# A change to a kernel

A Trainium2 kernel in Tile for eight cores. Each change is traced through the code before it is run; then its result is given, and at the end why.

## The inputs

From the reference program:

~~~python
D_MODEL = 1024
BATCH = 1
SEQ = 4096
DEPTH = 1
MIX_WIDTH = D_MODEL
A_WIDTH = MIX_WIDTH // 2
A_HEADS = 4
A_HEAD_DIM = A_WIDTH // A_HEADS
CHUNK = 128
CONV_K = 5
B_WIDTH = MIX_WIDTH - A_WIDTH
B_HEAD_DIM = 64
B_Q_HEADS = B_WIDTH // B_HEAD_DIM
B_KV_HEADS = 2
Q_PER_KV = B_Q_HEADS // B_KV_HEADS
WINDOW = 128
BLOCK = 128
N_BUCKETS = 32
MAX_DISTANCE = 128
EPS = 1e-6
NEG_INF = -1e30
IN_COLS = (2 * A_WIDTH + A_WIDTH + A_WIDTH + A_WIDTH + 4 * A_HEADS
           + B_WIDTH + 2 * B_KV_HEADS * B_HEAD_DIM + B_WIDTH)
kernel_name = 'hybrid_mlstm_swa_parallel_heads'
_drawn_inputs = setup_float32
def setup_float32(seed: int = 0) -> dict:
    key = jax.random.key(0)
    ks = jax.random.split(key, 12)
    f32 = jnp.float32
    x = jax.random.normal(ks[0], (BATCH, SEQ, D_MODEL), f32)
    norm_w = 1.0 + 0.02 * jax.random.normal(ks[1], (DEPTH, D_MODEL), f32)
    w_in = jax.random.normal(ks[2], (DEPTH, D_MODEL, IN_COLS), f32) * (D_MODEL ** -0.5)
    conv_w = jax.random.normal(ks[3], (DEPTH, CONV_K, 2 * A_WIDTH), f32) * (CONV_K ** -0.5)
    conv_b = 0.02 * jax.random.normal(ks[4], (DEPTH, 2 * A_WIDTH), f32)
    ig_b = 0.1 * jax.random.normal(ks[5], (DEPTH, 2 * A_HEADS), f32)
    fg_b = (jnp.tile(jnp.linspace(3.0, 6.0, A_HEADS, dtype=f32), 2)[None, :]
            + 0.1 * jax.random.normal(ks[6], (DEPTH, 2 * A_HEADS), f32))
    gate_b = jnp.concatenate([ig_b, fg_b], axis=-1)
    mhn_w = 1.0 + 0.02 * jax.random.normal(ks[7], (DEPTH, A_WIDTH), f32)
    sink = 0.5 * jax.random.normal(ks[8], (DEPTH, B_Q_HEADS), f32)
    rel_bias = 0.5 * jax.random.normal(ks[9], (N_BUCKETS, B_Q_HEADS), f32)
    w_out = jax.random.normal(ks[10], (DEPTH, MIX_WIDTH, D_MODEL), f32) * (MIX_WIDTH ** -0.5)
    final_norm_w = 1.0 + 0.02 * jax.random.normal(ks[11], (D_MODEL,), f32)
    return {'x': x, 'norm_w': norm_w, 'w_in': w_in, 'conv_w': conv_w, 'conv_b': conv_b,
            'gate_b': gate_b, 'mhn_w': mhn_w, 'sink': sink, 'rel_bias': rel_bias,
            'w_out': w_out, 'final_norm_w': final_norm_w}
def setup_float32(seed=0):
    import zlib
    import numpy as np
    out = dict(_drawn_inputs(seed))
    spreads = {}
    factors = {'norm_w': 3.337,
     'conv_b': 46.183,
     'mhn_w': 23.536,
     'sink': 64.0,
     'rel_bias': 3.081,
     'final_norm_w': 8.004}
    for name, (base, spread) in spreads.items():
        noise = np.random.default_rng([zlib.crc32(name.encode()), seed]).standard_normal(out[name].shape)
        drawn = base * np.exp(spread * noise) if base else spread * noise
        out[name] = jnp.asarray(drawn.astype(out[name].dtype))
    for name, factor in factors.items():
        out[name] = (out[name] * factor).astype(out[name].dtype)
    return out
def setup_inputs():
    return {k: jnp.asarray(v).astype(jnp.bfloat16) for k, v in setup_float32(0).items()}
~~~

## The kernel

This version passes the check below.

~~~python
import math
import ml_dtypes
import numpy as np
import concourse.bass as bass
import concourse.tile as tile
from concourse import mybir
from concourse.kernels.custom_comms.mesh import (
    tile_mesh_allgather_device,
    tile_mesh_alltoall_device,
)
F32 = mybir.dt.float32
BF = mybir.dt.bfloat16
AF = mybir.ActivationFunctionType
ALU = mybir.AluOpType
AX = mybir.AxisListType
GROUPS = [list(range(8))]
NEG = -1e30
EPS = 1e-6
LN2 = math.log(2.0)
LN_SCALE = -0.5 * math.log(128.0)
DBG = None
def input_shard_spec():
    return {}
def _bucket(rel):
    n = abs(rel)
    ret = 16 if rel > 0 else 0
    if n < 8:
        return ret + n
    starts = [8, 12, 16, 23, 32, 46, 64, 91]
    return ret + 7 + sum(1 for s in starts if n >= s)
def _consts():
    bf = np.zeros((128, 128 + 512 + 512 + 512 + 128), np.float32)
    bf[0, 1664:1792] = 1.0
    bf[64, 1664:1792] = 1.0
    bf[:, 0:128] = np.eye(128)
    s = np.arange(128)[:, None]
    t = np.arange(128)[None, :]
    bf[:, 128:640] = np.tile(np.where(s <= t, 0.0, NEG), (1, 4))
    bf[:, 640:1152] = np.tile(np.where(s >= t, 0.0, NEG), (1, 4))
    for d in range(512):
        rel = d - 255
        if d < 511 and abs(rel) <= 128:
            bf[_bucket(rel), 1152 + d] = 1.0
        else:
            bf[32, 1152 + d] = NEG
    f = np.zeros((128, 160), np.float32)
    f[:, 0:128] = np.eye(128)
    for p in range(128):
        half, q, r = p // 64, (p % 64) // 32, p % 32
        if r < 12:
            rep, h = r // 4, r % 4
            f[p, 128 + q * 4 + h] = 1.0
            if half == 0 and rep == 0:
                f[p, 136 + q * 4 + h] = 1.0
            f[p, 144] = -1.0 if rep >= 1 else 0.0
            f[p, 145] = -1.0 if rep >= 2 else 0.0
            f[p, 146 + (half * 8 + q * 4 + h) % 14] = 0.0
    g = np.zeros((128, 16), np.float32)
    for p in range(128):
        half, q, r = p // 64, (p % 64) // 32, p % 32
        if r < 12:
            g[p, half * 8 + q * 4 + r % 4] = 1.0
    f = np.concatenate([f[:, :146], g], axis=1)
    core = np.zeros((8, 128, 16), np.float32)
    for c in range(8):
        core[c, :, 0] = 1.0 if c > 0 else 0.0
        core[c, :, 1] = 1.0 if c < 7 else 0.0
        core[c, :, 2] = 0.0 if c > 0 else NEG
        core[c, :, 3] = 0.0 if c < 7 else NEG
        core[c, 0:32, 4 + c] = 1.0
        core[c, 32:64, 4 + 7 - c] = 1.0
        core[c, (c // 4) * 32 + c % 4, 12] = 1.0
        core[c, :, 13] = 1.0 if c < 4 else 0.0
        core[c, :, 14] = 0.0 if c < 4 else 1.0
    return bf.astype(ml_dtypes.bfloat16), f, core
def kernel(tc, ins, outs):
    nc = tc.nc
    cbf_np, cf_np, core_np = _consts()
    cbf_d = nc.inline_tensor(cbf_np, name="cbf")
    cf_d = nc.inline_tensor(cf_np, name="cf")
    core_d = nc.inline_tensor(core_np, name="corec")
    x = ins["x"][0]
    w_in = ins["w_in"][0]
    w_out = ins["w_out"][0]
    out = outs[0][0]
    import contextlib
    ET = mybir.EngineType
    es = contextlib.ExitStack()
    with es:
        cp = es.enter_context(tc.tile_pool(name="const", bufs=1, side="left"))
        pp = es.enter_context(tc.psum_pool(name="ps", bufs=1))
        dp = es.enter_context(tc.tile_pool(name="dr", bufs=1, space=bass.MemoryType.DRAM))
        e2s = contextlib.ExitStack()
        e2 = e2s.enter_context(tc.tile_pool(name="e2", bufs=1, side="left"))
        early = contextlib.ExitStack()
        ep = early.enter_context(tc.tile_pool(name="early", bufs=1, side="right"))
        es.enter_context(tc.manual_schedule(engines={ET.PE, ET.Activation, ET.DVE, ET.Pool}))
        NB = {"M": 4, "A": 2, "T": 1, "V": 1}
        def bank(shape, dt=F32, tag="M"):
            return pp.tile(shape, dt, tag=tag, name="bank" + tag, bufs=NB[tag])
        def dbg(name, ap):
            if DBG is None:
                return
            d = nc.dram_tensor(name, list(ap.shape), ap.dtype)
            nc.sync.dma_start(out=d[...], in_=ap)
            DBG[name] = 1
        clock = [0.0]
        def mm(out, lhsT, rhs, **kw):
            n = 1
            for d in rhs.shape[1:]:
                n *= d
            clock[0] += max(n, 56) / 1950.0
            return nc.tensor.matmul(out, lhsT, rhs, **kw)
        def tr(out, in_, idn):
            clock[0] += 0.066
            return nc.tensor.transpose(out, in_, idn)
        act = nc.scalar.activation
        vec = nc.vector
        flags = set()
        def need(flag):
            while flag not in flags:
                yield None
        def until(t):
            while clock[0] < t:
                yield None
        def run(streams, optional=()):
            st = [[g, tot, 0.0, False] for g, tot in streams]
            op = [[g, tot, 0.0, True] for g, tot in optional]
            while st:
                progressed = False
                for e in sorted(st + op, key=lambda e: e[2] / e[1]):
                    try:
                        c = next(e[0])
                    except StopIteration:
                        (op if e[3] else st).remove(e)
                        progressed = True
                        break
                    if c is not None:
                        e[2] += c
                        progressed = True
                        break
                if not progressed:
                    clock[0] += 0.5
        pid = nc.sync.partition_id()
        xs = cp.tile([128, 6, 1024], BF, name="xs")
        for i in range(4):
            nc.sync.dma_start(out=xs[:, 1 + i, :], in_=x[bass.ds(pid * 512 + i * 128, 128), :])
        cbf = cp.tile([128, 1792], BF, name="cbf_s")
        cf = cp.tile([128, 162], F32, name="cf_s")
        pc = cp.tile([128, 16], F32, name="pc_s")
        prow = ep.tile([128, 128], BF, name="prow")
        nc.vector.memset(prow[:], 0.0)
        gb = cp.tile([128, 16], BF, name="gb")
        sinkb = cp.tile([128, 8], BF, name="sinkb")
        rb = cp.tile([64, 8], BF, name="rb")
        vec.memset(rb[:], 0.0)
        vec.memset(rb[32:33, :], 1.0)
        mhnb = cp.tile([128, 512], BF, name="mhnb")
        fnwb = cp.tile([128, 1024], BF, name="fnwb")
        nc.scalar.dma_start(out=cbf[:, 0:128], in_=cbf_d[:, 0:128])
        warm = cp.tile([128, 1], F32, name="warm")
        vec.memset(warm[:], 1.0)
        act(out=warm[:], in_=warm[:], func=AF.Exp)
        nc.gpsimd.dma_start(out=prow[0:40, :], in_=ins["conv_w"][0].rearrange("j (c p) -> (j c) p", p=128))
        nc.gpsimd.dma_start(out=prow[40:48, :], in_=ins["conv_b"][0].rearrange("(c p) -> c p", p=128))
        nc.gpsimd.dma_start(out=prow[48:56, :], in_=ins["norm_w"][0].rearrange("(c p) -> c p", p=128))
        nc.gpsimd.dma_start(out=rb[0:32, :], in_=ins["rel_bias"][:, :])
        def wload(c0, name="w", pool=e2, n=512, bufs=4):
            t = pool.tile([128, 8, n], BF, name=name, bufs=bufs)
            nc.sync.dma_start(out=t[:], in_=w_in[:, c0:c0 + n].rearrange("(k p) c -> p k c", p=128))
            return t
        wv = wload(1024)
        nc.sync.dma_start(out=cbf[:, 1152:1792], in_=cbf_d[:, 1152:1792])
        nc.sync.dma_start(out=cf[:], in_=cf_d[:, :])
        nc.sync.dma_start(out=pc[:], in_=core_d[bass.ds(pid, 1), :, :].rearrange("a p k -> (a p) k"))
        wg = wload(2560, "wg", ep, 16, 1)
        nc.sync.dma_start(out=xs[:, 0, :], in_=x[bass.ds((pid * 512 + 3968) % 4096, 128), :])
        nc.sync.dma_start(out=xs[:, 5, :], in_=x[bass.ds((pid * 512 + 512) % 4096, 128), :])
        nc.sync.dma_start(out=gb[:], in_=ins["gate_b"][0:1, :].to_broadcast([128, 16]))
        nc.sync.dma_start(out=sinkb[:], in_=ins["sink"][0:1, :].to_broadcast([128, 8]))
        wkvb = wload(3088, "wkvb", e2, 256, 1)
        wqb = wload(2576)
        ident = cbf[:, 0:128]
        identf = cf[:, 0:128]
        lnsc = cp.tile([128, 3], F32, name="lnsc")
        vec.memset(lnsc[:, 0:1], LN_SCALE - LN2)
        vec.memset(lnsc[:, 1:2], LN_SCALE - 2 * LN2)
        vec.memset(lnsc[:, 2:3], -LN2)
        onesf = cp.tile([64, 128], F32, name="onesf")
        vec.memset(onesf[:], 1.0)
        mhalf = cp.tile([128, 4], F32, name="mhalf")
        vec.memset(mhalf[:], -0.5)
        WG = ep.tile([128, 8, 128], BF, name="WG")
        vec.memset(WG[:], 0.0)
        LT = cp.tile([128, 512], BF, name="LT")
        vec.memset(LT[64:128, :], 1.0)
        LTc = cp.tile([128, 4, 128], BF, name="LTc")
        vec.memset(LTc[64:128, :, :], 1.0)
        RB = cp.tile([128, 512], BF, name="RB")
        vec.memset(RB[0:64, :], 1.0)
        vaug = cp.tile([128, 4, 4, 130], BF, name="vaug")
        vec.memset(vaug[:, :, :, 128:130], 1.0)
        z1 = ep.tile([64, 2], F32, name="z1")
        vec.memset(z1[:, 0:1], 0.0)
        vec.memset(z1[:, 1:2], 1.0)
        mo = cp.tile([64, 9], F32, name="mo")
        vec.memset(mo[:], 0.0)
        pprow = bank([128, 64], BF)
        tr(pprow[:], prow[0:64, :], cbf[0:64, 0:64])
        pcol = cp.tile([128, 64], F32, name="pcol")
        vec.tensor_copy(pcol[:], pprow[:])
        prb = bank([8, 512])
        mm(prb[:], rb[:, 0:8], cbf[0:64, 1152:1664], start=True, stop=True)
        rbt = ep.tile([8, 512], BF, name="rbt")
        vec.tensor_copy(rbt[:], prb[:])
        tscr = dp.tile([8, 128, 512], BF, name="tscr")
        nc.sync.dma_start(out=tscr[:, :, :], in_=rbt[:].unsqueeze(1).to_broadcast([8, 128, 512]))
        wk = wload(512)
        Bm = cp.tile([128, 8, 384], BF, name="Bm")
        ta = tscr[:, :, :]
        nc.sync.dma_start(out=Bm[:], in_=bass.AP(ta.tensor, ta.offset + 127, [[511, 128], [65536, 8], [1, 384]]))
        wq = wload(0)
        nc.sync.dma_start(out=cbf[:, 128:1152], in_=cbf_d[:, 128:1152])
        nc.sync.dma_start(out=mhnb[:], in_=ins["mhn_w"][0:1, :].to_broadcast([128, 512]))
        nc.sync.dma_start(out=fnwb[:], in_=ins["final_norm_w"][:].unsqueeze(0).to_broadcast([128, 1024]))
        def rsqrt(dst, src, scale, eps):
            nc.gpsimd.tensor_scalar(out=dst, in0=src, scalar1=scale, scalar2=eps, op0=ALU.mult, op1=ALU.add)
            nc.gpsimd.tensor_tensor(out=dst, in0=dst, in1=mhalf[:, 0:dst.shape[1]], op=ALU.pow)
        ss = cp.tile([128, 6], F32, name="ss")
        rs = cp.tile([128, 6], F32, name="rs")
        hT = e2.tile([128, 8, 768], BF, name="hT")
        HM = 128
        hns = {}
        def norm_a(i):
            hn = ep.tile([128, 1024], BF, name="hn", bufs=4)
            hns[i] = hn
            act(out=hn[:], in_=xs[:, i, :], func=AF.Square, accum_out=ss[:, i:i + 1])
            rsqrt(rs[:, i:i + 1], ss[:, i:i + 1], 1.0 / 1024, EPS)
            if i == 0:
                vec.tensor_tensor(out=rs[:, 0:1], in0=rs[:, 0:1], in1=pc[:, 0:1], op=ALU.mult)
            if i == 5:
                vec.tensor_tensor(out=rs[:, 5:6], in0=rs[:, 5:6], in1=pc[:, 1:2], op=ALU.mult)
            vec.tensor_scalar(out=hn[:], in0=xs[:, i, :], scalar1=rs[:, i:i + 1], scalar2=None, op0=ALU.mult)
        def norm_b(i):
            pt = bank([128, 8, 128], BF, "A")
            for k in range(8):
                tr(pt[:, k, :], hns[i][:, k * 128:(k + 1) * 128], ident)
            vec.tensor_tensor(
                out=hT[:, :, i * 128:(i + 1) * 128], in0=pt[:],
                in1=pcol[:, 48:56].unsqueeze(2).to_broadcast([128, 8, 128]), op=ALU.mult)
        def vproj(c):
            pv = bank([128, 512])
            for k in range(8):
                mm(pv[:], hT[:, k, HM + c * 128:HM + (c + 1) * 128], wv[:, k, :], start=(k == 0), stop=(k == 7))
            act(out=vaug[:, c, :, 0:128], in_=pv[:].rearrange("p (h d) -> p h d", h=4), func=AF.Copy)
        norm_a(1)
        norm_a(2)
        norm_b(1)
        norm_a(3)
        norm_b(2)
        norm_a(4)
        norm_b(3)
        vproj(0)
        for half in range(2):
            for q in range(2):
                p0 = half * 64 + q * 32
                g0 = half * 8 + q * 4
                for r in range(3):
                    vec.tensor_copy(WG[:, :, p0 + r * 4:p0 + r * 4 + 4], wg[:, :, g0:g0 + 4])
        norm_b(4)
        norm_a(0)
        norm_a(5)
        gsel = cp.tile([128, 16], F32, name="gsel")
        vec.tensor_tensor(out=gsel[:], in0=gb[:], in1=cf[:, 146:162], op=ALU.mult)
        gbias = cp.tile([128, 1], F32, name="gbias")
        vec.tensor_reduce(out=gbias[:], in_=gsel[:], axis=AX.X, op=ALU.add)
        pg = bank([128, 512])
        for k in range(8):
            mm(pg[:], WG[:, k, :], hT[:, k, HM:HM + 512], start=(k == 0), stop=(k == 7))
        def rev(ap):
            return ap[:, ::-1]
        fv = ep.tile([128, 512], F32, name="fv")
        af = ep.tile([128, 512], F32, name="af")
        li = ep.tile([64, 512], F32, name="li")
        lf = ep.tile([64, 512], F32, name="lf")
        Fc = ep.tile([64, 512], F32, name="Fc")
        av = ep.tile([64, 512], F32, name="av")
        cm = ep.tile([64, 512], F32, name="cm")
        ab = cp.tile([64, 2], F32, name="ab")
        abg = cp.tile([64, 8, 2], F32, name="abg")
        def split3(outs_, v, n, tmp):
            t0 = ep.tile([64, n], BF, name="sp0" + tmp)
            e1 = ep.tile([64, n], F32, name="sp1" + tmp)
            t1 = ep.tile([64, n], BF, name="sp2" + tmp)
            c = n / 512.0
            vec.tensor_copy(t0[:], v)
            yield c
            vec.scalar_tensor_tensor(out=e1[:], in0=t0[:], scalar=cf[0:64, 144:145], in1=v, op0=ALU.mult, op1=ALU.add)
            yield c
            vec.tensor_copy(t1[:], e1[:])
            yield c
            for dst, a, b in outs_:
                vec.scalar_tensor_tensor(out=dst, in0=t1[a:b, :], scalar=cf[a:b, 145:146], in1=e1[a:b, :], op0=ALU.mult, op1=ALU.add)
                yield c
        vproj(1)
        act(out=fv[64:128, :], in_=pg[64:128, :], func=AF.Identity, bias=gbias[64:128, :])
        act(out=li[0:32, :], in_=pg[0:32, :], func=AF.Identity, bias=gbias[0:32, :])
        act(out=rev(li[32:64, :]), in_=pg[32:64, :], func=AF.Identity, bias=gbias[32:64, :])
        act(out=af[64:128, :], in_=fv[64:128, :], func=AF.Abs)
        act(out=af[64:128, :], in_=af[64:128, :], func=AF.Exp, scale=-1.0)
        act(out=af[64:128, :], in_=af[64:128, :], func=AF.Ln, bias=1.0)
        norm_b(0)
        norm_b(5)
        diag = ep.tile([128, 40, 128], BF, name="diag")
        for i in range(40):
            ii = (i % 5) * 8 + (4, 5, 6, 7, 0, 1, 2, 3)[i // 5]
            nc.gpsimd.tensor_scalar(out=diag[:, ii, :], in0=ident, scalar1=pcol[:, ii:ii + 1], scalar2=0.0, op0=ALU.mult, op1=ALU.add)
        vproj(2)
        vproj(3)
        Mx = cp.tile([64, 513], F32, name="Mx")
        Mv = Mx[:, 1:513]
        Mc = Mx[:, 0:512:128]
        Me = Mx[:, 128:513:128]
        ddb = cp.tile([128, 8], F32, name="ddb")
        dlb = cp.tile([128, 8, 8], F32, name="dlb")
        Wt = cp.tile([128, 4, 2, 4], F32, name="Wt")
        FL = cp.tile([128, 4, 2, 4], F32, name="FL")
        def gate_chain():
            vec.scalar_tensor_tensor(out=lf[0:32, :], in0=fv[64:96, :], scalar=0.0, in1=af[64:96, :], op0=ALU.min, op1=ALU.subtract)
            vec.scalar_tensor_tensor(out=rev(lf[32:64, :]), in0=fv[96:128, :], scalar=0.0, in1=af[96:128, :], op0=ALU.min, op1=ALU.subtract)
            yield 1
            vec.tensor_tensor_scan(out=Fc[:], data0=z1[:, 1:2].to_broadcast([64, 512]), data1=lf[:], initial=0.0, op0=ALU.mult, op1=ALU.add)
            yield 1
            vec.tensor_tensor(out=av[:], in0=li[:], in1=Fc[:], op=ALU.subtract)
            vec.tensor_copy(ab[:, 1:2], Fc[:, 511:512])
            yield 1
            vec.tensor_tensor_scan(out=cm[:], data0=av[:], data1=z1[:, 0:1].to_broadcast([64, 512]), initial=-3.0e38, op0=ALU.max, op1=ALU.add)
            vec.tensor_copy(ab[:, 0:1], cm[:, 511:512])
            tile_mesh_allgather_device(tc, abg[:], ab[:], "R p f -> S p R f", replica_groups=GROUPS)
            t0 = clock[0]
            yield 1
            yield from split3([(LT[0:32, :], 0, 32), (rev(LT[32:64, :]), 32, 64)], av[:], 512, "w")
            yield from until(t0 + 12)
            abo = cp.tile([64, 8, 2], F32, name="abo")
            vec.tensor_copy(abo[0:32, :, :], abg[0:32, :, :])
            vec.tensor_copy(abo[32:64, ::-1, :], abg[32:64, :, :])
            vec.tensor_tensor_scan(out=mo[:, 1:9], data0=abo[:, :, 0], data1=abo[:, :, 1], initial=0.0, op0=ALU.max, op1=ALU.add)
            mo2 = cp.tile([64, 8], F32, name="mo2")
            vec.tensor_tensor(out=mo2[:], in0=mo[:, 0:8], in1=pc[0:64, 4:12], op=ALU.mult)
            vec.tensor_reduce(out=Mx[:, 0:1], in_=mo2[:], axis=AX.X, op=ALU.add)
            vec.tensor_scalar(out=Mx[:, 1:513], in0=cm[:], scalar1=Mx[:, 0:1], scalar2=None, op0=ALU.max)
            yield 1
            dd = cp.tile([64, 8], F32, name="dd")
            vec.tensor_tensor(out=dd[:], in0=mo[:, 0:8], in1=abo[:, :, 1], op=ALU.add)
            vec.tensor_tensor(out=dd[:], in0=dd[:], in1=mo[:, 1:9], op=ALU.subtract)
            dl = cp.tile([64, 8], F32, name="dl")
            vec.tensor_tensor(out=dl[:, 0:4], in0=Mc, in1=Me, op=ALU.subtract)
            vec.tensor_scalar(out=dl[:, 4:8], in0=Mc, scalar1=-1.0, scalar2=Mx[:, 0:1], op0=ALU.mult, op1=ALU.add)
            act(out=dd[:], in_=dd[:], func=AF.Exp)
            act(out=dl[:], in_=dl[:], func=AF.Exp)
            yield 1
            TW = ep.tile([128, 512], F32, name="TW")
            for a, b in ((0, 32), (32, 64)):
                f = rev if a else (lambda t: t)
                vec.tensor_tensor(
                    out=f(TW[a:b, :]).rearrange("p (c t) -> p c t", c=4), in0=av[a:b, :].rearrange("p (c t) -> p c t", c=4),
                    in1=Me[a:b, :].unsqueeze(2).to_broadcast([32, 4, 128]), op=ALU.subtract)
                yield 1
                vec.tensor_tensor(out=f(TW[64 + a:64 + b, :]), in0=Fc[a:b, :], in1=Mv[a:b, :], op=ALU.add)
                yield 1
            vec.tensor_scalar(out=dd[:], in0=dd[:], scalar1=pc[0:64, 12:13], scalar2=None, op0=ALU.mult)
            dlm = cp.tile([64, 8, 8], F32, name="dlm")
            vec.tensor_tensor(
                out=dlm[:], in0=dl[:].unsqueeze(1).to_broadcast([64, 8, 8]),
                in1=cf[0:64, 136:144].unsqueeze(2).to_broadcast([64, 8, 8]), op=ALU.mult)
            yield 1
            ptw = bank([128, 4, 128])
            for c in range(4):
                tr(ptw[:, c, :], TW[:, c * 128:(c + 1) * 128], identf)
            pdl = bank([128, 72])
            mm(pdl[:, 0:64], onesf[:], dlm[:].rearrange("p a b -> p (a b)"), start=True, stop=True)
            mm(pdl[:, 64:72], onesf[:], dd[:], start=True, stop=True)
            pv4 = ptw[:].rearrange("p c (g r) -> p c g r", r=32)
            for q in range(2):
                act(out=Wt[:, :, q, :], in_=pv4[:, :, q, 0:4], func=AF.Exp, bias=lnsc[:, 0:1])
                act(out=FL[:, :, q, :], in_=pv4[:, :, 2 + q, 0:4], func=AF.Exp, scale=-1.0)
            vec.tensor_copy(dlb[:].rearrange("p a b -> p (a b)"), pdl[:, 0:64])
            vec.tensor_copy(ddb[:], pdl[:, 64:72])
            flags.add("weights")
            yield 2
            nM = ep.tile([64, 512], F32, name="nM")
            vec.tensor_scalar(out=nM[:], in0=Mv, scalar1=-1.0, scalar2=None, op0=ALU.mult)
            yield 1
            yield from split3([(RB[64:96, :], 0, 32), (rev(RB[96:128, :]), 32, 64)], nM[:], 512, "w")
            Mcs = cp.tile([64, 4], BF, name="Mcs")
            yield from split3([(Mcs[0:32, :], 0, 32), (rev(Mcs[32:64, :]), 32, 64)], Mc, 4, "c")
            vec.tensor_copy(LTc[0:64, :, :], Mcs[:].unsqueeze(2).to_broadcast([64, 4, 128]))
            flags.add("gates")
            yield 1
        kbT = cp.tile([128, 768], BF, name="kbT")
        vb = cp.tile([128, 6, 2, 64], BF, name="vb")
        qbT = cp.tile([128, 4, 512], BF, name="qbT")
        negt = cp.tile([128, 2, 128], BF, name="negt")
        sinkf = cp.tile([128, 8], F32, name="sinkf")
        nsink = cp.tile([128, 8], F32, name="nsink")
        def attn_proj():
            for half in range(2):
                pq = bank([128, 384])
                for k in range(8):
                    mm(pq[:], wkvb[:, k, 0:128], hT[:, k, half * 384:(half + 1) * 384], start=(k == 0), stop=(k == 7))
                act(out=kbT[:, half * 384:(half + 1) * 384], in_=pq[:], func=AF.Copy)
                yield 1.6
            for ct in range(4):
                pq = bank([128, 512])
                for k in range(8):
                    mm(pq[:], wqb[:, k, ct * 128:(ct + 1) * 128], hT[:, k, HM:HM + 512], start=(k == 0), stop=(k == 7))
                for e in range(2):
                    g, j = (2 * ct + e) // 4, (2 * ct + e) % 4
                    act(out=qbT[g * 64:(g + 1) * 64, j, :], in_=pq[e * 64:(e + 1) * 64, :], func=AF.Copy, scale=0.125)
                yield 2.1
            for i in range(6):
                pq = bank([128, 128])
                for k in range(8):
                    mm(pq[:], hT[:, k, i * 128:(i + 1) * 128], wkvb[:, k, 128:256], start=(k == 0), stop=(k == 7))
                vec.tensor_copy(vb[:, i, :, :], pq[:].rearrange("p (g d) -> p g d", g=2))
                yield 0.5
            for e in range(2):
                vec.tensor_copy(negt[:, e, :], pc[:, 2 + e:3 + e].to_broadcast([128, 128]))
            vec.tensor_scalar(out=sinkf[:], in0=sinkb[:], scalar1=LN2, scalar2=None, op0=ALU.add)
            vec.tensor_scalar(out=nsink[:], in0=sinkb[:], scalar1=-1.0, scalar2=None, op0=ALU.mult)
            yield 0.1
        chain = gate_chain()
        run([(attn_proj(), 14.2)], [(chain, 22)])
        qkT = cp.tile([128, 8, 512], BF, name="qkT")
        def conv(ct, pre):
            pcv = bank([128, 512])
            for j in range(5):
                mm(pcv[:], diag[:, j * 8 + ct, :], pre[:, j:j + 512], start=(j == 0), stop=False)
            mm(pcv[:], prow[:, :], ident[:, 40 + ct:41 + ct].to_broadcast([128, 512]), start=False, stop=True)
            th = ep.tile([128, 512], F32, name="thc", bufs=2)
            act(out=th[:], in_=pcv[:], func=AF.Tanh, scale=0.5)
            vec.scalar_tensor_tensor(out=qkT[:, ct, :], in0=th[:], scalar=1.0, in1=pcv[:], op0=ALU.add, op1=ALU.mult)
        def qk_proj():
            prev = None
            for ct in (4, 5, 6, 7, 0, 1, 2, 3):
                wt = wq if ct < 4 else wk
                w0 = (ct % 4) * 128
                pre = ep.tile([128, 516], BF, name="qkpre", bufs=3)
                for half in range(2):
                    pq = bank([128, 258])
                    for k in range(8):
                        mm(pq[:], wt[:, k, w0:w0 + 128], hT[:, k, 126 + half * 258:126 + (half + 1) * 258], start=(k == 0), stop=(k == 7))
                    act(out=pre[:, half * 258:(half + 1) * 258], in_=pq[:], func=AF.Copy)
                    yield 1.06
                if prev is not None:
                    conv(*prev)
                    if prev[0] == 7:
                        flags.add("kconv")
                    yield 1.56
                prev = (ct, pre)
            conv(*prev)
            yield 1.56
        wp = cp
        yb = cp.tile([128, 4, 512], BF, name="yb")
        def attention():
            live = {}
            blk = {}
            pts = {}
            for t in range(18):
                if t < 16:
                    b, j = t // 4, t % 4
                    if j == 0:
                        blk[b] = (wp.tile([128, 8], F32, name="nm", bufs=2), wp.tile([128, 8], F32, name="sm", bufs=2))
                    nm, sm = blk[b]
                    Ps = []
                    for g in range(2):
                        gs = slice(g * 64, (g + 1) * 64)
                        h = g * 4 + j
                        ps = bank([128, 384], F32, "A")
                        edge = b in (0, 3)
                        mm(ps[:], qbT[gs, j, b * 128:(b + 1) * 128], kbT[gs, b * 128:b * 128 + 384], start=True, stop=not edge)
                        if edge:
                            e0 = 0 if b == 0 else 256
                            mm(ps[:, e0:e0 + 128], cbf[gs, 1664:1792], negt[gs, 0 if b == 0 else 1, :], start=False, stop=True)
                        sb = wp.tile([128, 384], F32, name="sb", bufs=3)
                        vec.tensor_tensor_reduce(out=sb[:], in0=ps[:], in1=Bm[:, h, :], scale=-1.0, scalar=nsink[:, h:h + 1], op0=ALU.add, op1=ALU.min, accum_out=nm[:, h:h + 1])
                        P = wp.tile([128, 384], BF, name="P", bufs=4)
                        act(out=P[:], in_=sb[:], func=AF.Exp, bias=nm[:, h:h + 1], scale=-1.0, accum_out=sm[:, h:h + 1])
                        Ps.append(P)
                    live[t] = Ps
                yield 0.33
                if 1 <= t <= 16:
                    pT = bank([128, 2, 3, 128], BF, "T")
                    for g in range(2):
                        for kt in range(3):
                            tr(pT[:, g, kt, :], live[t - 1][g][:, kt * 128:(kt + 1) * 128], ident)
                    PTb = wp.tile([128, 2, 3, 128], BF, name="PTb", bufs=2)
                    if t % 3 == 0:
                        act(out=PTb[:], in_=pT[:], func=AF.Copy)
                    else:
                        vec.tensor_copy(PTb[:], pT[:])
                    pts[t - 1] = PTb
                yield 0.33
                if t >= 2:
                    b, j = (t - 2) // 4, (t - 2) % 4
                    if j == 0:
                        pv = bank([128, 8, 64], F32, "V")
                    for g in range(2):
                        for kt in range(3):
                            mm(pv[:, g * 4 + j, :], pts[t - 2][:, g, kt, :], vb[:, b + kt, g, :], start=(kt == 0), stop=(kt == 2))
                    if j == 3:
                        nm, sm = blk[b]
                        esk = wp.tile([128, 8], F32, name="esk", bufs=2)
                        vec.tensor_tensor(out=esk[:], in0=sinkf[:], in1=nm[:], op=ALU.add)
                        act(out=esk[:], in_=esk[:], func=AF.Exp)
                        rd = wp.tile([128, 8], F32, name="rd", bufs=2)
                        vec.scalar_tensor_tensor(out=rd[:], in0=sm[:], scalar=2.0, in1=esk[:], op0=ALU.mult, op1=ALU.add)
                        vec.reciprocal(out=rd[:], in_=rd[:])
                        vec.tensor_tensor(
                            out=yb[:, b, :].rearrange("p (h d) -> p h d", h=8), in0=pv[:],
                            in1=rd[:].unsqueeze(2).to_broadcast([128, 8, 64]), op=ALU.mult)
                        flags.add(("yb", b))
                yield 0.33
        kw = cp.tile([128, 2, 4, 4, 128], BF, name="kw")
        Lst = cp.tile([128, 8, 4, 130], BF, name="Lst")
        Cin = cp.tile([128, 8, 130], BF, name="Cin")
        Sst = cp.tile([128, 8, 130], BF, name="Sst")
        exch = []
        def states():
            vec.memset(Sst[:, :, 128:130], 0.0)
            yield from need("kconv")
            yield from need("weights")
            for hp in range(2):
                pk = bank([128, 2, 4, 128], BF)
                for hh in range(2):
                    for c in range(4):
                        tr(pk[:, hh, c, :], qkT[:, 4 + hp * 2 + hh, c * 128:(c + 1) * 128], ident)
                yield 0.5
                for hh in range(2):
                    for d in range(2):
                        h = hp * 2 + hh
                        vec.tensor_tensor(
                            out=kw[:, d, h, :, :], in0=pk[:, hh, :, :],
                            in1=Wt[:, :, d, h].unsqueeze(2).to_broadcast([128, 4, 128]), op=ALU.mult)
                    yield 0.5
            for h in range(4):
                for d in range(2):
                    hd = d * 4 + h
                    order = (0, 1, 2, 3) if d == 0 else (3, 2, 1, 0)
                    pu = [bank([128, 2, 256]) for _ in range(2)]
                    for i, c in enumerate(order):
                        mm(pu[i // 2][:, i % 2, 0:129], kw[:, d, h, c, :], vaug[:, c, h, 0:129], start=True, stop=True)
                    prev = None
                    for i, c in enumerate(order):
                        u = pu[i // 2][:, i % 2, 0:129]
                        dst = Sst[:, hd, 0:129] if i == 3 else Lst[:, hd, order[i + 1], 0:129]
                        if i == 0:
                            act(out=dst, in_=u, func=AF.Copy)
                        else:
                            vec.scalar_tensor_tensor(out=dst, in0=prev, scalar=dlb[:, hd, i:i + 1], in1=u, op0=ALU.mult, op1=ALU.add)
                        prev = dst
                    yield 0.6
            Sx = cp.tile([128, 8, 130], BF, name="Sx")
            tile_mesh_alltoall_device(tc, Sx[:], Sst[:], replica_groups=GROUPS)
            exch.append((Sx, clock[0] + 11))
            yield 0.1
        attn = attention()
        run([(qk_proj(), 29.5), (chain, 10), (states(), 12)], [(attn, 16.0)])
        early.close()
        wo = wload(1536)
        wz = wload(2048)
        wzb = wload(3344)
        wt_o = []
        for half in range(2):
            t = cp.tile([128, 8, 512], BF, name="wout%d" % half)
            nc.sync.dma_start(out=t[:], in_=w_out[:, half * 512:(half + 1) * 512].rearrange("(k p) c -> p k c", p=128))
            wt_o.append(t)
        mp = es.enter_context(tc.tile_pool(name="mid", bufs=1, side="right", reuse_waits="tile"))
        to = mp.tile([128, 4, 512], BF, name="to")
        sza = mp.tile([128, 4, 512], BF, name="sza")
        szb = mp.tile([128, 4, 512], BF, name="szb")
        PT = mp.tile([128, 8, 512], BF, name="PT")
        qsl = mp.tile([128, 8, 512], BF, name="qsl")
        def gates_out():
            vec.tensor_scalar(out=mhnb[:], in0=mhnb[:], scalar1=0.5, scalar2=None, op0=ALU.mult)
            for wt, dst in ((wo, to), (wz, sza), (wzb, szb)):
                for c in range(4):
                    pz = bank([128, 512])
                    for k in range(8):
                        mm(pz[:], hT[:, k, HM + c * 128:HM + (c + 1) * 128], wt[:, k, :], start=(k == 0), stop=(k == 7))
                    if dst is to:
                        act(out=to[:, c, :], in_=pz[:], func=AF.Tanh, scale=0.5)
                    else:
                        th = mp.tile([128, 512], F32, name="th", bufs=2)
                        act(out=th[:], in_=pz[:], func=AF.Tanh, scale=0.5)
                        vec.scalar_tensor_tensor(out=dst[:, c, :], in0=th[:], scalar=1.0, in1=pz[:], op0=ALU.add, op1=ALU.mult)
                        if dst is sza:
                            nc.gpsimd.tensor_tensor(out=sza[:, c, :], in0=sza[:, c, :], in1=mhnb[:], op=ALU.mult)
                    yield 2.1
        def scan():
            Sx, t0 = exch[0]
            yield from until(t0)
            G = mp.tile([128, 9, 130], F32, name="G")
            vec.memset(G[:, 0, :], 0.0)
            vec.tensor_scalar(out=G[:, 1:9, :], in0=Sx[:], scalar1=pc[:, 13:14], scalar2=None, op0=ALU.mult)
            vec.scalar_tensor_tensor(out=G[:, 1:9, :], in0=Sx[:, ::-1, :], scalar=pc[:, 14:15], in1=G[:, 1:9, :], op0=ALU.mult, op1=ALU.add)
            yield 1
            for i in range(7):
                vec.scalar_tensor_tensor(out=G[:, i + 1, :], in0=G[:, i, :], scalar=ddb[:, i:i + 1], in1=G[:, i + 1, :], op0=ALU.mult, op1=ALU.add)
                yield 0.5
            Cs = mp.tile([128, 8, 130], BF, name="Cs")
            vec.tensor_scalar(out=Cs[:], in0=G[:, 0:8, :], scalar1=pc[:, 13:14], scalar2=None, op0=ALU.mult)
            vec.scalar_tensor_tensor(out=Cs[:], in0=G[:, 7::-1, :], scalar=pc[:, 14:15], in1=Cs[:], op0=ALU.mult, op1=ALU.add)
            tile_mesh_alltoall_device(tc, Cin[:], Cs[:], replica_groups=GROUPS)
            exch.append(clock[0] + 11)
            yield 0.5
        def decays():
            def rt(hd):
                t = mp.tile([128, 512], BF, name="RT", bufs=2)
                vec.tensor_scalar(out=t[:], in0=RB[:], scalar1=cf[:, 128 + hd:129 + hd], scalar2=None, op0=ALU.mult)
                return t
            order = [(h, d) for h in range(4) for d in range(2)]
            nxt = rt(0)
            late = []
            for n, (h, d) in enumerate(order):
                hd = d * 4 + h
                if d == 0:
                    pqk = bank([128, 512])
                    for c in range(4):
                        mm(pqk[:, c * 128:(c + 1) * 128], qkT[:, 4 + h, c * 128:(c + 1) * 128], qkT[:, h, c * 128:(c + 1) * 128], start=True, stop=True)
                    qk = mp.tile([128, 512], BF, name="qk", bufs=2)
                    act(out=qk[:], in_=pqk[:], func=AF.Copy)
                RT = nxt
                pe = bank([128, 512])
                mm(pe[:], ident, cbf[:, 128 + d * 512:640 + d * 512], start=True, stop=False, skip_group_check=True)
                for c in range(4):
                    sl = slice(c * 128, (c + 1) * 128)
                    mm(pe[:, sl], LT[:, sl], RT[:, sl], start=False, stop=True, skip_group_check=True)
                E = mp.tile([128, 512], BF, name="E", bufs=2)
                act(out=E[:], in_=pe[:], func=AF.Exp, bias=lnsc[:, 1:2])
                for f in late:
                    f()
                late = []
                if n < 7:
                    h1, d1 = order[n + 1]
                    nxt = rt(d1 * 4 + h1)
                yield 0.7
                pl = bank([128, 512])
                for c in range(4):
                    sl = slice(c * 128, (c + 1) * 128)
                    mm(pl[:, sl], LTc[:, c, :], RT[:, sl], start=True, stop=True)
                El = mp.tile([128, 512], BF, name="El", bufs=2)
                act(out=El[:], in_=pl[:], func=AF.Exp, bias=lnsc[:, 2:3])
                vec.tensor_tensor(out=PT[:, hd, :], in0=E[:], in1=qk[:], op=ALU.mult)
                late.append(lambda El=El, hd=hd, h=h: vec.tensor_tensor(out=qsl[:, hd, :], in0=El[:], in1=qkT[:, h, :], op=ALU.mult))
                yield 0.4
            for f in late:
                f()
            flags.add("decays")
        def merge(b):
            for hd in range(8):
                i = b if hd < 4 else 3 - b
                if i:
                    t = Lst[:, hd, b, 0:129]
                    vec.scalar_tensor_tensor(out=t, in0=Cin[:, hd, 0:129], scalar=dlb[:, hd, 4 + i:5 + i], in1=t, op0=ALU.mult, op1=ALU.add)
                    if hd % 2:
                        yield 0.3
        yas = {}
        def mlstm():
            yield from need("decays")
            while len(exch) < 2:
                yield None
            yield from until(exch[1])
            for b in range(4):
                yield from merge(b)
                nmr = []
                den = mp.tile([128, 2, 4], F32, name="den", bufs=2)
                for d in range(2):
                    for hp in range(2):
                        pn = bank([128, 2, 256], F32, "M" if hp else "A")
                        for hh in range(2):
                            h = hp * 2 + hh
                            hd = d * 4 + h
                            o = pn[:, hh, 0:129]
                            first = b == (0 if d == 0 else 3)
                            st = Cin[:, hd, 0:129] if first else Lst[:, hd, b, 0:129]
                            mm(o, PT[:, hd, b * 128:(b + 1) * 128], vaug[:, b, h, 0:129], start=True, stop=False)
                            mm(o, qsl[:, hd, b * 128:(b + 1) * 128], st, start=False, stop=True)
                        vec.tensor_copy(den[:, d, hp * 2:hp * 2 + 2], pn[:, :, 128])
                        nmr.append(pn)
                    yield 0.6
                rden = mp.tile([128, 2, 4], F32, name="rden", bufs=2)
                vec.scalar_tensor_tensor(out=den[:], in0=den[:], scalar=-1.0, in1=den[:], op0=ALU.mult, op1=ALU.max)
                vec.tensor_tensor(out=den[:], in0=den[:], in1=FL[:, b, :, :], op=ALU.max)
                vec.reciprocal(out=rden[:], in_=den[:])
                hs = mp.tile([128, 4, 128], BF, name="hs", bufs=2)
                for h in range(4):
                    tf = mp.tile([128, 128], F32, name="tf", bufs=2)
                    act(out=tf[:], in_=nmr[h // 2][:, h % 2, 0:128], func=AF.Copy, scale=rden[:, 0, h:h + 1])
                    vec.scalar_tensor_tensor(out=hs[:, h, :], in0=nmr[2 + h // 2][:, h % 2, 0:128], scalar=rden[:, 1, h:h + 1], in1=tf[:], op0=ALU.mult, op1=ALU.add)
                yield 0.6
                h2 = mp.tile([128, 4, 128], BF, name="h2", bufs=2)
                vec.scalar_tensor_tensor(out=h2[:].rearrange("p h d -> p (h d)"), in0=to[:, b, :], scalar=1.0, in1=hs[:].rearrange("p h d -> p (h d)"), op0=ALU.add, op1=ALU.mult)
                sq = mp.tile([128, 4], F32, name="sq", bufs=2)
                for h in range(4):
                    jk = mp.tile([128, 128], BF, name="jk", bufs=2)
                    act(out=jk[:], in_=h2[:, h, :], func=AF.Square, accum_out=sq[:, h:h + 1])
                rh = mp.tile([128, 4], F32, name="rh", bufs=2)
                rsqrt(rh[:], sq[:], 1.0 / 128, 4.0 * EPS)
                yield 0.6
                vec.tensor_tensor(out=h2[:], in0=h2[:], in1=rh[:].unsqueeze(2).to_broadcast([128, 4, 128]), op=ALU.mult)
                ya = mp.tile([128, 512], BF, name="ya", bufs=2)
                vec.tensor_tensor(out=ya[:], in0=h2[:].rearrange("p h d -> p (h d)"), in1=sza[:, b, :], op=ALU.mult)
                yas[b] = ya
                flags.add(("ya", b))
                yield 0.6
        def outputs():
            for b in range(4):
                yield from need(("ya", b))
                vec.tensor_tensor(out=yb[:, b, :], in0=yb[:, b, :], in1=szb[:, b, :], op=ALU.mult)
                py = bank([128, 8, 128], BF, "T")
                for k in range(4):
                    tr(py[:, 4 + k, :], yb[:, b, k * 128:(k + 1) * 128], ident)
                yield 0.3
                for k in range(4):
                    tr(py[:, k, :], yas[b][:, k * 128:(k + 1) * 128], ident)
                yT = wp2.tile([128, 8, 128], BF, name="yT")
                act(out=yT[:], in_=py[:], func=AF.Copy)
                yield 0.3
                r = wp2.tile([128, 1024], F32, name="r")
                fs = wp2.tile([128, 1], F32, name="fs")
                for half in range(2):
                    po = bank([128, 512], F32, ("V", "M")[half])
                    for k in range(8):
                        mm(po[:], yT[:, k, :], wt_o[half][:, k, :], start=(k == 0), stop=(k == 7))
                    vec.tensor_tensor(out=r[:, half * 512:(half + 1) * 512], in0=po[:], in1=xs[:, 1 + b, half * 512:(half + 1) * 512], op=ALU.add)
                    yield 2.1
                mine = wp2.tile([128, 1024], BF, name="mine")
                act(out=mine[:], in_=r[:], func=AF.Square, accum_out=fs[:])
                fr = wp2.tile([128, 1], F32, name="fr")
                rsqrt(fr[:], fs[:], 1.0 / 1024, EPS)
                yield 0.2
                vec.scalar_tensor_tensor(out=mine[:], in0=r[:], scalar=fr[:], in1=fnwb[:], op0=ALU.mult, op1=ALU.mult)
                every = lp.tile([128, 8, 1024], BF, name="every", bufs=2)
                tile_mesh_allgather_device(tc, every[:], mine[:], "R p f -> S p R f", replica_groups=GROUPS)
                nc.sync.dma_start(
                    out=out[:, :].rearrange("(r b p) f -> b p r f", r=8, b=4)[b], in_=every[:])
                yield 0.2
        ml = mlstm()
        run([(gates_out(), 25.2), (attn, 14.0), (decays(), 8.8), (scan(), 10.0)], [(ml, 20.0)])
        e2s.close()
        lp = es.enter_context(tc.tile_pool(name="late", bufs=1, side="left", reuse_waits="tile"))
        wp2 = es.enter_context(tc.tile_pool(name="work", bufs=2, side="left", reuse_waits="tile"))
        run([(ml, 14.0), (outputs(), 20.0)])
~~~

## The check

Each version is built for the chip and then run in the instruction-level simulator with its race detector on. The run must end, and the outputs must be finite and agree with the reference within bounds. A version can fail by a data race, a semaphore race, a deadlock, NaN or inf, wrong values, a read of memory that it has not written, or a refusal by the build. The simulator fills memory that was never written with NaN and refuses most reads of bytes that still belong to an earlier tile. Tile gives a tile its slot at its first write; tiles of one tag take their slots in the order in which the code first writes them, while other ready work may be reordered; a deadlock over slots is found when the kernel is built.

## Change 1, to the kernel above

~~~diff
--- before.py
+++ after.py
@@ -209,20 +209,6 @@
         tr(pprow[:], prow[0:64, :], cbf[0:64, 0:64])
         pcol = cp.tile([128, 64], F32, name="pcol")
         vec.tensor_copy(pcol[:], pprow[:])
-        prb = bank([8, 512])
-        mm(prb[:], rb[:, 0:8], cbf[0:64, 1152:1664], start=True, stop=True)
-        rbt = ep.tile([8, 512], BF, name="rbt")
-        vec.tensor_copy(rbt[:], prb[:])
-        tscr = dp.tile([8, 128, 512], BF, name="tscr")
-        nc.sync.dma_start(out=tscr[:, :, :], in_=rbt[:].unsqueeze(1).to_broadcast([8, 128, 512]))
-        wk = wload(512)
-        Bm = cp.tile([128, 8, 384], BF, name="Bm")
-        ta = tscr[:, :, :]
-        nc.sync.dma_start(out=Bm[:], in_=bass.AP(ta.tensor, ta.offset + 127, [[511, 128], [65536, 8], [1, 384]]))
-        wq = wload(0)
-        nc.sync.dma_start(out=cbf[:, 128:1152], in_=cbf_d[:, 128:1152])
-        nc.sync.dma_start(out=mhnb[:], in_=ins["mhn_w"][0:1, :].to_broadcast([128, 512]))
-        nc.sync.dma_start(out=fnwb[:], in_=ins["final_norm_w"][:].unsqueeze(0).to_broadcast([128, 1024]))
         def rsqrt(dst, src, scale, eps):
             nc.gpsimd.tensor_scalar(out=dst, in0=src, scalar1=scale, scalar2=eps, op0=ALU.mult, op1=ALU.add)
             nc.gpsimd.tensor_tensor(out=dst, in0=dst, in1=mhalf[:, 0:dst.shape[1]], op=ALU.pow)
@@ -253,6 +239,11 @@
             for k in range(8):
                 mm(pv[:], hT[:, k, HM + c * 128:HM + (c + 1) * 128], wv[:, k, :], start=(k == 0), stop=(k == 7))
             act(out=vaug[:, c, :, 0:128], in_=pv[:].rearrange("p (h d) -> p h d", h=4), func=AF.Copy)
+        diag = ep.tile([128, 40, 128], BF, name="diag")
+        def diags(a, b):
+            for i in range(a, b):
+                ii = (i % 5) * 8 + (4, 5, 6, 7, 0, 1, 2, 3)[i // 5]
+                nc.gpsimd.tensor_scalar(out=diag[:, ii, :], in0=ident, scalar1=pcol[:, ii:ii + 1], scalar2=0.0, op0=ALU.mult, op1=ALU.add)
         norm_a(1)
         norm_a(2)
         norm_b(1)
@@ -260,7 +251,22 @@
         norm_b(2)
         norm_a(4)
         norm_b(3)
+        diags(0, 20)
         vproj(0)
+        prb = bank([8, 512])
+        mm(prb[:], rb[:, 0:8], cbf[0:64, 1152:1664], start=True, stop=True)
+        rbt = ep.tile([8, 512], BF, name="rbt")
+        vec.tensor_copy(rbt[:], prb[:])
+        tscr = dp.tile([8, 128, 512], BF, name="tscr")
+        nc.sync.dma_start(out=tscr[:, :, :], in_=rbt[:].unsqueeze(1).to_broadcast([8, 128, 512]))
+        wk = wload(512)
+        Bm = cp.tile([128, 8, 384], BF, name="Bm")
+        ta = tscr[:, :, :]
+        nc.sync.dma_start(out=Bm[:], in_=bass.AP(ta.tensor, ta.offset + 127, [[511, 128], [65536, 8], [1, 384]]))
+        wq = wload(0)
+        nc.sync.dma_start(out=cbf[:, 128:1152], in_=cbf_d[:, 128:1152])
+        nc.sync.dma_start(out=mhnb[:], in_=ins["mhn_w"][0:1, :].to_broadcast([128, 512]))
+        nc.sync.dma_start(out=fnwb[:], in_=ins["final_norm_w"][:].unsqueeze(0).to_broadcast([128, 1024]))
         for half in range(2):
             for q in range(2):
                 p0 = half * 64 + q * 32
@@ -270,6 +276,7 @@
         norm_b(4)
         norm_a(0)
         norm_a(5)
+        diags(20, 40)
         gsel = cp.tile([128, 16], F32, name="gsel")
         vec.tensor_tensor(out=gsel[:], in0=gb[:], in1=cf[:, 146:162], op=ALU.mult)
         gbias = cp.tile([128, 1], F32, name="gbias")
@@ -311,10 +318,6 @@
         act(out=af[64:128, :], in_=af[64:128, :], func=AF.Ln, bias=1.0)
         norm_b(0)
         norm_b(5)
-        diag = ep.tile([128, 40, 128], BF, name="diag")
-        for i in range(40):
-            ii = (i % 5) * 8 + (4, 5, 6, 7, 0, 1, 2, 3)[i // 5]
-            nc.gpsimd.tensor_scalar(out=diag[:, ii, :], in0=ident, scalar1=pcol[:, ii:ii + 1], scalar2=0.0, op0=ALU.mult, op1=ALU.add)
         vproj(2)
         vproj(3)
         Mx = cp.tile([64, 513], F32, name="Mx")
@@ -340,7 +343,7 @@
             t0 = clock[0]
             yield 1
             yield from split3([(LT[0:32, :], 0, 32), (rev(LT[32:64, :]), 32, 64)], av[:], 512, "w")
-            yield from until(t0 + 12)
+            yield from until(t0 + 10)
             abo = cp.tile([64, 8, 2], F32, name="abo")
             vec.tensor_copy(abo[0:32, :, :], abg[0:32, :, :])
             vec.tensor_copy(abo[32:64, ::-1, :], abg[32:64, :, :])
@@ -430,7 +433,7 @@
             vec.tensor_scalar(out=nsink[:], in0=sinkb[:], scalar1=-1.0, scalar2=None, op0=ALU.mult)
             yield 0.1
         chain = gate_chain()
-        run([(attn_proj(), 14.2)], [(chain, 22)])
+        run([(attn_proj(), 14.2)], [(chain, 6)])
         qkT = cp.tile([128, 8, 512], BF, name="qkT")
         def conv(ct, pre):
             pcv = bank([128, 512])
@@ -565,7 +568,7 @@
             exch.append((Sx, clock[0] + 11))
             yield 0.1
         attn = attention()
-        run([(qk_proj(), 29.5), (chain, 10), (states(), 12)], [(attn, 16.0)])
+        run([(qk_proj(), 29.5), (chain, 6), (states(), 8)], [(attn, 18.0)])
         early.close()
         wo = wload(1536)
         wz = wload(2048)
@@ -709,8 +712,8 @@
                 rsqrt(rh[:], sq[:], 1.0 / 128, 4.0 * EPS)
                 yield 0.6
                 vec.tensor_tensor(out=h2[:], in0=h2[:], in1=rh[:].unsqueeze(2).to_broadcast([128, 4, 128]), op=ALU.mult)
-                ya = mp.tile([128, 512], BF, name="ya", bufs=2)
-                vec.tensor_tensor(out=ya[:], in0=h2[:].rearrange("p h d -> p (h d)"), in1=sza[:, b, :], op=ALU.mult)
+                ya = sza[:, b, :]
+                vec.tensor_tensor(out=ya, in0=h2[:].rearrange("p h d -> p (h d)"), in1=sza[:, b, :], op=ALU.mult)
                 yas[b] = ya
                 flags.add(("ya", b))
                 yield 0.6
@@ -747,8 +750,8 @@
                     out=out[:, :].rearrange("(r b p) f -> b p r f", r=8, b=4)[b], in_=every[:])
                 yield 0.2
         ml = mlstm()
-        run([(gates_out(), 25.2), (attn, 14.0), (decays(), 8.8), (scan(), 10.0)], [(ml, 20.0)])
+        run([(gates_out(), 25.2), (attn, 9.0), (decays(), 6.0), (scan(), 2.0), (ml, 9.0)])
         e2s.close()
         lp = es.enter_context(tc.tile_pool(name="late", bufs=1, side="left", reuse_waits="tile"))
         wp2 = es.enter_context(tc.tile_pool(name="work", bufs=2, side="left", reuse_waits="tile"))
-        run([(ml, 14.0), (outputs(), 20.0)])
+        run([(outputs(), 20.0)])
~~~

### Trace

1. The hunks, in order.
 - Hunk 1 removes the `prb`/`rbt`/`tscr`/`wk`/`Bm`/`wq`/`cbf[:, 128:1152]`/`mhnb`/`fnwb` block from its place before `rsqrt`.
 - Hunk 2 declares `diag` (pool `ep`) early, with a helper `diags(a, b)` on Pool.
 - Hunk 3 calls `diags(0, 20)` before `vproj(0)` and puts the removed block after it (one "M" bank, two "w" slots, the DRAM tile).
 - Hunks 4 and 5 call `diags(20, 40)` after `norm_a(5)` and remove the old loop.
 - Hunk 6 changes `t0 + 12` to `t0 + 10`. Hunks 7 and 8 change weights of `run`.
 - Hunk 9 makes `ya` an alias of `sza[:, b, :]`, dropping a two-slot tag.
 - Hunk 10 makes `ml` a required stream of the third `run`, with new weights. The last `run` has `outputs()` only.

2. Moved block: does any reader come before its new writer? `wk` and `wq` are read in `qk_proj`, `Bm` in `attention`, `cbf[:, 128:1152]` in `decays`, `mhnb` in `gates_out` and `fnwb` in `outputs`. All of these are emitted in later `run` calls. Between the old and new places stand `rsqrt`, `norm_a`, `norm_b` and `vproj`, which read `cbf[:, 0:128]`, `pcol`, `xs`, `hT` and `wv` only. No reader is overtaken.

3. Moved block: can the sync queue lock up? The store to `tscr` waits for `rbt`, hence for the `prb` matmul, which now follows `vproj(0)` on PE. `vproj(0)` needs `wv` and `hT` of tile 1, hence `xs` and `ident`. The loads of `xs[:, 1..4]`, `wv`, `cbf[:, 1152:1792]`, `wg`, `pc` and `xs` 0 and 5 are all written in the code before the `tscr` store, and `ident` comes on the scalar queue. Nothing that `vproj(0)` needs sits behind `tscr`. Tag "w" is still first written in the order `wv, wqb, wk, wq`, four slots for `bufs=4`; `wo` is the fifth and follows the uses of `wv`. The "M" bank `prb` has its one reader, the `rbt` copy, right behind it.

4. `diags`: do the operands exist, and is coverage whole? `pcol` is copied on DVE before any call and `ident` is defined above. For i=0, ii=4; for i=19, ii=4·8+7=39; the first call covers ct 4 to 7 with all five taps. i=20 gives ii=0 and i=39 gives ii=35, so the second covers ct 0 to 3. All 40 are written before `conv`, which runs in the second `run`. The Pool operands are SBUF (`ident`, `pcol`), legal for an engine that cannot reach PSUM.

5. Pool neighbours: could the 20 tiles block something in a cycle? The `rsqrt` pairs of `norm_a(1..4)` come ahead of them. Those of `norm_a(0)` and `norm_a(5)` come after and start later, but `diags` waits only on `pcol` and `ident`, both long since issued. That is delay, not a cycle. `diag` stays in the same pool under the same size, so `ep` does not grow.

6. Weights and `until` in runs 1 and 2: do they carry correctness? They only select emission order. With `chain` at 6 less of it is emitted beside `attn_proj()`; the rest is emitted in run 2, where `chain` is required, so "weights" and "gates" are set before `early.close()`. `states` waits by `need("kconv")` and `need("weights")`. The read of `abg` after 10 modelled microseconds is a tile access following the allgather that writes it, with waits generated from that dependence, not from `clock`. The allgather's body is not printed.

7. PSUM in run 2: `ptw` and `pdl` are two "M" banks written and read inside one segment of `chain`. `pu` is two, also within one segment. `pk` is held over yields, one of four; the remaining three serve `pq` and `pcv`, each drained in the segment that fills it. `chain` cannot hold its pair while `pk` is held, since `pk` follows "weights".

8. Run 3: `ml` and `attn` both use tag "A", two banks. `mlstm` fills one "A" bank for d=0 and one for d=1, yields after d=1, and frees them only at the `tf`/`hs` instructions. If an `attn` score step were emitted at that yield, `mm(ps...)` would want a third "A" bank, and its `tensor_tensor_reduce` would stand on DVE ahead of the `hs` instructions that free one: a deadlock. Can the emitter produce this?

9. `ml` passes `while len(exch) < 2` only after `scan` appends the second entry. `scan` has weight 2.0. It yields 1, then seven times 0.5, so the segment with the second alltoall is chosen at e[2]=4.5, ratio 2.25. `run` picks the smallest ratio that makes progress. `gates_out` ends at 25.2/25.2=1.0. `decays` ends at 8·1.1/6.0≈1.47. `attn`, even if none of it had been emitted before, has 18·0.99=17.82, so at most 17.82/9.0=1.98. None of these three ever yields None, so each is exhausted before a stream at 2.25 is chosen. `attn` is finished before `exch` gets its second entry, whatever run 2 left over. The feared interleaving cannot arise.

10. Does run 3 end? With the other streams gone, `ml` waits for `exch[1]`, and each idle pass adds 0.5 to `clock`, so it proceeds. "decays" is set by then. `ml` then runs alone: per b it takes two "A" and two "M" banks, all freed by instructions emitted in the same b before the next b's matmuls. `rden`, `hs`, `h2`, `sq` are consumed within their b. The four values needed by `outputs` must all survive, which a two-slot `ya` could not have done with `outputs` emitted afterwards; `sza` has four separate rows.

11. The alias: `out=ya` and `in1=sza[:, b, :]` name the same bf16 bytes at the same positions, a same-position in-place write with no shifted overlap. The Trainium skill warns about partial overlap in the two-port modes of single-source instructions; `tensor_tensor` has no such mode. The `sza` row is written by DVE, scaled by Pool, then read and overwritten by DVE, all as accesses of one tile. Its gating value has no reader afterwards. `yas[b][:, k * 128:(k + 1) * 128]` slices a [128, 512] pattern, the same four blocks as before, with the same bf16 rounding. `sza` lives in `mp`, which is open to the end.

12. `e2s.close()`: `hT` and the weights are last used in run 3. `ml` no longer spans the closure, and `lp` and `wp2` are as before. Run 4 finds all `("ya", b)` flags set, and `yb` is complete because `attn` ended in run 2.

13. Weighing: the riskiest new access is the "A" bank sharing of `ml` with `attn`, closed by `while len(exch) < 2` together with scan's weight of 2.0 (2.25 against at most 1.98). The in-place `sza` write is closed by its exact overlap. What remains is the unprinted body of the collectives, whose emission order is kept. The forecast is a pass.

Verdict before the run: it passes the check (chance of passing: 88 in 100).

### Result

The version passed the check.

## Why change 1 passed

A near version deadlocked:

~~~text
concourse.bass_interp.DeadlockException: Deadlock detected!
Tile ya_2040 (needed by I-2041, InstTensorTensor from kernel.py::716) is waiting for a slot of tag 'ya' (without tag= or offset=, a tile's tag is its name) of pool 'mid' (bufs=2); all of that tag's slots are held by ya_1906, ya_1973.
If the tiles on a line above must be live at the same time, raise bufs= for their tag or give some of them another tag.
Core 0, ins I-2042, InstTensorScalarPtr from kernel.py::668 deadlocked waiting for instruction I-2041, InstTensorTensor from kernel.py::716 to start in instruction I-2042
[cut]
~~~

From that version to this one:

~~~diff
--- before.py
+++ after.py
@@ -713,6 +713,6 @@
                 yield 0.6
                 vec.tensor_tensor(out=h2[:], in0=h2[:], in1=rh[:].unsqueeze(2).to_broadcast([128, 4, 128]), op=ALU.mult)
-                ya = mp.tile([128, 512], BF, name="ya", bufs=2)
-                vec.tensor_tensor(out=ya[:], in0=h2[:].rearrange("p h d -> p (h d)"), in1=sza[:, b, :], op=ALU.mult)
+                ya = sza[:, b, :]
+                vec.tensor_tensor(out=ya, in0=h2[:].rearrange("p h d -> p (h d)"), in1=sza[:, b, :], op=ALU.mult)
                 yas[b] = ya
                 flags.add(("ya", b))
~~~

The easiest place to break is the new list in which `ml` is required, `(ml, 9.0)` in the third `run`, followed by `run([(outputs(), 20.0)])`. All four trips of `mlstm` are now emitted before the first reader of `yas[b]`, so four results must be live together.

The near version kept `ya = mp.tile([128, 512], BF, name="ya", bufs=2)`. Its message shows the effect: `ya_2040` waits for a slot of tag `ya`, both slots being held by `ya_1906` and `ya_1973`. The only readers that could free them, the `tr(py[:, k, :], yas[b]...` transposes in `outputs`, come later in the program. I-2042, from another line, is reported stuck behind I-2041.

`ya = sza[:, b, :]` removes the tag: `sza` is one tile with a separate row for each of the four b. Each row's gating value has no later reader, and the in-place `tensor_tensor` overlaps it exactly.

In the kernel before the change two slots were protected because `outputs()` shared the last `run` with `ml`, which was only optional in the third. The deciding rule, that when all of a tag's slots are held one must be freed before a further tile gets its slot, is in the message; here `manual_schedule` keeps the readers that would free one behind the waiting write. It is a build-time deadlock, so the near version gives no program for a chip.

The trace in hindsight. The forecast was right. Step 10 decided it: four values must survive, "which a two-slot `ya` could not have done with `outputs` emitted afterwards". The near run confirms this at the third tile. Step 11 closes the alias.

Step 2 is false in "read `cbf[:, 0:128]`, `pcol`, `xs`, `hT` and `wv` only": `rsqrt` also reads `mhalf` and `ss`, `norm_a` reads `rs`, and `norm_b` reads the `hn` tiles. These are written before use, so the conclusion holds.

Step 9's sums recount: 25.2/25.2=1.0, 8.8/6.0≈1.47, 17.82/9.0=1.98, against 4.5/2.0=2.25. Step 13 ranks the "A" banks as riskiest; the near run stopped on the `ya` slots, which this version no longer has.

Step 6 rested on the unprinted collective body; the pass settles that doubt for the simulator only.

To carry over. When a producer stream is moved wholly ahead of its consumer stream, count how many of its tiles are then live together and compare that with the tag's `bufs`, or check that each value has its own place.
